# A change to a kernel

A Trainium2 kernel in raw Bass. Each change is traced through the code before it is run; then its result is given, and at the end why.

## The inputs

From the reference program:

~~~python
D_MODEL = 1024
BATCH = 1
SEQ = 256
DEPTH = 2
A_HEADS = 16
A_KV_HEADS = 4
A_HEAD_DIM = 64
A_REP = A_HEADS // A_KV_HEADS
IDX_HEADS = 8
IDX_DIM = 64
IDX_TOPK_MAX = 256
Q_BLOCK = 128
A_Q = A_HEADS * A_HEAD_DIM
A_KV = A_KV_HEADS * A_HEAD_DIM
A_IN = A_Q + 2 * A_KV + IDX_HEADS * IDX_DIM + IDX_DIM + IDX_HEADS
A_SPLITS = (A_Q, A_Q + A_KV, A_Q + 2 * A_KV, A_Q + 2 * A_KV + IDX_HEADS * IDX_DIM,
            A_Q + 2 * A_KV + IDX_HEADS * IDX_DIM + IDX_DIM)
B_HEADS = 4
B_DK = D_MODEL // 2 // B_HEADS
B_DV = D_MODEL // B_HEADS
B_GATE_RANK = 16
B_GATE_TAU = 16.0
B_CHUNK = 64
B_QK = B_HEADS * B_DK
B_V = B_HEADS * B_DV
B_IN = 2 * B_QK + 2 * B_V + B_GATE_RANK
B_SPLITS = (B_QK, 2 * B_QK, 2 * B_QK + B_V, 2 * B_QK + 2 * B_V)
D_FF = 4 * D_MODEL
ROPE_THETA = 500000.0
ROT_DIM = A_HEAD_DIM // 4
LN_EPS = 1e-5
RMS_EPS = 1e-6
DN_ALPHA = (2 * DEPTH) ** 0.25
DN_BETA = (8 * DEPTH) ** -0.25
N_A_LAYERS = (DEPTH + 1) // 2
N_B_LAYERS = DEPTH // 2
N_MIXERS = 2
def setup_inputs(seed=0):
    out = dict(first_inputs(seed))
    for name, value in second_inputs(seed + 1).items():
        if name != "x":
            out[name + "_2"] = value
    return out
def setup_inputs(seed=0):
    import zlib
    import numpy as np
    out = dict(_drawn_inputs(seed))
    spreads = {}
    factors = {'b_b_a': 7.078,
     'b_g_norm': 8.0,
     'mla_q_norm_2': 8.0,
     'mla_kv_norm_2': 8.0,
     'hgrn_lb_logits_2': 8.0,
     'hgrn_out_norm_2': 5.923}
    for name, (base, spread) in spreads.items():
        noise = np.random.default_rng([zlib.crc32(name.encode()), seed]).standard_normal(out[name].shape)
        drawn = base * np.exp(spread * noise) if base else spread * noise
        out[name] = __import__('jax').numpy.asarray(drawn.astype(out[name].dtype))
    for name, factor in factors.items():
        out[name] = (out[name] * factor).astype(out[name].dtype)
    return out
~~~

## The kernel

This version passes the check below. Parts that the changes do not touch are left out, as marked.

~~~python
from contextlib import ExitStack
import numpy as np
import concourse.bass as bass
from concourse import mybir
from concourse.alu_op_type import AluOpType as ALU
F32 = mybir.dt.float32
F32R = mybir.dt.float32r
I32 = mybir.dt.int32
ACT = mybir.ActivationFunctionType
AX_X = mybir.AxisListType.X
P = 128
SEQ = 256
# ... lines 13 to 51 left out
LEVELS = [128, 64, 32, 16, 8, 4, 2, 1]
# ... lines 53 to 56 left out
def build(nc, t, out):
    with ExitStack() as ctx:
        def sb(name, shape, dt=F32):
            return ctx.enter_context(nc.sbuf_tensor(name, shape, dt))
# ... lines 61 to 65 left out
        ps = ctx.enter_context(nc.psum_tensor("ps", [P, 8, 512], F32))
# ... lines 67 to 83 left out
        ident = sb("ident", [P, P])
# ... lines 85 to 99 left out
        masks = sb("masks", [P, 8, P])
        alowT = sb("alowT", [B_RANK, SEQ])
        def bank(b, n=512):
            return ps[:, b, 0:n]
        def banks(b, n):
            return ps[:, b : b + n, :].rearrange("p b c -> p (b c)")
        width = []
        source = []
        first = {}
# ... lines 109 to 171 left out
        square_chunks("hgrn_gate", t["hgrn_w_in_2"][0], 3072)
# ... lines 173 to 175 left out
        N_CHUNKS = len(width)
# ... lines 177 to 183 left out
        def _(sp):
# ... lines 185 to 187 left out
            for n in range(N_CHUNKS):
                if n == 1:
                    load_x(1)
                src, k, cols = source[n]
# ... lines 192 to 194 left out
                sp.dma_start(dst, src).then_inc(s[f"raw_landed{n % RING}"], 16)
# ... lines 196 to 202 left out
        ikw = sb("ikw", [P, TT, A_SMALL])
# ... lines 204 to 211 left out
        work = sb("work", [P, TT, 2, SEQ])
        top8 = sb("top8", [P, TT, 8])
# ... lines 214 to 218 left out
        negmax = sb("negmax", [P, 4, 4])
        rowsum = sb("rowsum", [P, TT, A_HEADS])
        rinv = sb("rinv", [P, TT, A_HEADS])
# ... lines 222 to 231 left out
        rot4 = sb("rot4", [P, 4, 256])
        q4 = [half(0, 0).rearrange("p (h n) -> p h n", h=4), half(0, 1).rearrange("p (h n) -> p h n", h=4)]
        k4 = [half(1, 0).rearrange("p (h n) -> p h n", h=4), half(1, 1).rearrange("p (h n) -> p h n", h=4)]
        g4 = [half(2, 0).rearrange("p (h n) -> p h n", h=4), half(2, 1).rearrange("p (h n) -> p h n", h=4)]
        expo = [half(3, 0), half(3, 1)]
        decayed = [half(7, 0), half(7, 1)]
# ... lines 238 to 243 stand in the diff
        gn = y[:, 0, :]
        gained = buf[3][:, :].rearrange("p (t c) -> p t c", t=TT)
        ss = sb("ss", [P, TT, 8])
        warm = sb("warm", [P, 1])
        ptok = buf[0][:, 0:512].rearrange("p (t c) -> p t c", t=TT)
# ... lines 249 to 265 left out
        PLACE = ((0, 1, 2, 3), (0, 2, 1, 3))
# ... lines 267 to 275 left out
        def step_bank(c, n_step):
            return 4 + 2 * (n_step % 2) if c == 0 else 2 + 2 * c + n_step % 2
# ... lines 278 to 282 left out
        def _(pool):
            n_step = [0]
            def step(ins):
                ins.then_inc(s["pool_step"], 1)
                n_step[0] += 1
                pool.wait_ge(s["pool_step"], n_step[0])
            g = nc.gpsimd
            step(g.memset(ident[:, :], 0.0))
            g.affine_select(out=ident[:, :], in_=ident[:, :], compare_op=ALU.not_equal, fill=1.0, base=0,
# ... lines 292 to 328 left out
            def note(ins):
                ins.then_inc(s["pool_step"], 1)
                n_step[0] += 1
            def rotate(v, n_heads, cos, sin, hd, tt, scratch, signal=None):
                c = cos[:, tt, :].unsqueeze(1).broadcast_to([P, n_heads, hd])
                sn = sin[:, tt, :].unsqueeze(1).broadcast_to([P, n_heads, hd])
                a, b, e, f = (scratch[:, q, 0 : n_heads * hd].rearrange("p (h d) -> p h d", h=n_heads) for q in range(4))
                t1, t2 = v[:, :, 0:hd], v[:, :, hd : 2 * hd]
                note(g.tensor_tensor(a, t1, c, ALU.mult))
                note(g.tensor_tensor(b, t2, sn, ALU.mult))
                note(g.tensor_tensor(e, t2, c, ALU.mult))
# ... lines 340 to 349 left out
            def rotate_both(v, n_heads):
                c, sn = (tb[:, :, :].unsqueeze(2).broadcast_to([P, TT, n_heads, ROT]) for tb in (cosA, sinA))
                a, b, e, f = (rot4[:, q, 0 : TT * n_heads * ROT].rearrange("p (t h d) -> p t h d", t=TT, h=n_heads) for q in range(4))
                t1, t2 = v[:, :, :, 0:ROT], v[:, :, :, ROT : 2 * ROT]
                note(g.tensor_tensor(a, t1, c, ALU.mult))
                note(g.tensor_tensor(b, t2, sn, ALU.mult))
                note(g.tensor_tensor(e, t2, c, ALU.mult))
                step(g.tensor_tensor(f, t1, sn, ALU.mult))
                note(g.tensor_tensor(t1, a, b, ALU.subtract))
# ... lines 359 to 363 left out
            rotate_both(ikw[:, :, 0:A_HD].unsqueeze(2), 1)
            for tt in range(TT):
                last = g.tensor_copy(ikdup[:, tt, :, :], ikw[:, tt, 0:A_HD].unsqueeze(1).broadcast_to([P, 2, A_HD]))
# ... lines 367 to 371 left out
            for tt in range(TT):
                g.tensor_copy(kdup[:, tt, :, :, :], kvi[:, tt, 0:256].rearrange("p (h d) -> p h d", d=A_HD).unsqueeze(2)
                              .broadcast_to([P, A_KV, 2, A_HD])).then_inc(s["k_rotated"], 1)
# ... lines 375 to 386 left out
            for m in range(1, 8):
                lv = LEVELS[m]
                v = masks[:, m - 1, :].rearrange("p (b e c) -> p b e c", e=2, c=lv)
                step(g.memset(masks[:, m - 1, :], 0.0))
                step(g.memset(v[:, :, 1, :], 1.0))
                step(g.affine_select(out=v[:, :, 1, :], in_=v[:, :, 1, :], compare_op=ALU.is_ge, fill=0.0, base=0,
# ... lines 393 to 399 stand in the diff
            roots(0)
            load_ln(1)
            roots(1)
            load_ln(2)
            for h in range(4):
                pool.dma_start(gn[:, 256 * h : 256 * h + 256], t["b_g_norm"][0].partition_broadcast(P)).then_inc(s["gn_landed"], 16)
# ... lines 406 to 423 left out
            pool.dma_start(ptok, t["p_2"][0, 0].rearrange("(t p) d -> p t d", p=P)).then_inc(s["p_landed"], 16)
            roots(4)
            load_ln(5)
            roots(5)
            load_ln(6)
            pool.wait_ge(s["src_ready"], ready(T_X7, 1))
# ... lines 430 to 435 stand in the diff
            pool.dma_start(ptok, t["p_2"][1, 0].rearrange("(t p) d -> p t d", p=P)).then_inc(s["p_landed"], 16)
            roots(6)
            load_ln(7)
            roots(7)
        @block.tensor
        def _(pe):
            mm = nc.tensor.matmul
            def head_rows(h):
                return slice(64 * (h % 2), 64 * (h % 2) + 64)
            def three(o, a, b, start, stop):
                mm(o, a[0], b[0], start=start, stop=False)
                mm(o, a[1], b[0], start=False, stop=False)
                return mm(o, a[0], b[1], start=False, stop=stop)
# ... lines 449 to 453 left out
            def rows(n, k, cols, k0, total_k, outs, src=(xh, xl), operand=None, within=None):
                w = weights(n, k, cols)
                for step, (part, w_part) in enumerate(((0, 0), (0, 1), (1, 0))):
                    for kk in range(k):
                        if operand and step != 1 and (kk == 0 or k0 + kk == KD // 2):
                            operand_ready(operand[0], operand[1], (k0 + kk) // (KD // 2), part)
                        for tt, cs, o in outs:
                            last = mm(o, src[part][:, k0 + kk, tt * P : (tt + 1) * P], w[w_part][:, kk, cs],
# ... lines 462 to 465 left out
            def operand_ready(j, tt, hf, part):
                pe.wait_ge(s["turn_lo" if part else "turn_hi"], 4 * j + 2 * tt + hf + 1)
            def by_rows(n, k, cols, k0, total_k, outs, src=(xh, xl)):
                take(n)
                rows(n, k, cols, k0, total_k, outs, src).then_inc(s["w_done"], 1)
            def by_halves(j, first_parts, held, half):
                for c in range(2):
                    for q, (n, part) in enumerate(held):
# ... lines 474 to 479 left out
                        last = part(c)
# ... lines 481 to 484 left out
            def to_norm(j, downs, slots, ready):
                def part(q, tt, c):
# ... lines 487 to 492 left out
                for q in range(len(downs)):
                    pe.wait_ge(s["h_lo"], ready[q])
                    take(downs[q])
                    for c in range(2):
                        last = part(q, 0, c)
                last.then_inc(s["acc_done"], 1)
                by_halves(j, [], [(downs[q], lambda c, q=q: part(q, 1, c)) for q in range(len(downs))], "half_done")
            def wide(base):
                return [(tt, slice(512 * c, 512 * c + 512), bank(base + 2 * tt + c)) for tt in range(TT) for c in range(2)]
# ... lines 502 to 516 left out
            def by_tile(j, src, n0, done, half, j_next, side=None):
                def part(q, c):
# ... lines 519 to 521 left out
                if j not in TURNED_BEFORE:
                    turn_tile(j, src, 0)
                for q in range(4):
                    if q == 3:
                        if side is not None:
                            pe.wait_ge(s["side_out"], side + 4)
                        turn_tile(j, src, 1)
# ... lines 529 to 531 left out
                if j_next is None:
                    for i in range(2, len(LAST_PARTS)):
# ... lines 534 to 536 left out
                        for q in range(4):
                            last = rows(n0 + q, 2, D, 2 * q, KD, [(tt, slice(c0, c1), bank(LAST_BANKS[i], c1 - c0))], operand=(j, 1))
# ... lines 539 to 542 left out
                else:
                    by_halves(j_next, [(n0, lambda c: part(0, c))], [(n0 + q, lambda c, q=q: part(q, c)) for q in range(1, 4)], half)
            def rows_chunk(j, n, tt, o, at=None, within=None):
                w = weights(n, KD, FG)
                for step, (part, w_part) in enumerate(((0, 0), (0, 1), (1, 0))):
                    for kk in range(KD):
                        if step != 1 and kk % (KD // 2) == 0:
                            operand_ready(j, tt, kk // (KD // 2), part)
                        last = mm(o, (xh, xl)[part][:, kk, P * tt : P * tt + P], w[w_part][:, kk, :],
# ... lines 552 to 585 left out
            def turn_tile(j, src, tt):
# ... lines 587 to 589 left out
                for hf in range(2):
                    if j > 0:
                        pe.wait_ge(s["src_ready"], ready(j, tt, hf, j in BY_HALF))
                    for q in range(4):
                        last = nc.tensor.transpose(ps[:, 4 + 2 * tt + hf, P * q : P * q + P],
                                                   src[:, tt, P * (4 * hf + q) : P * (4 * hf + q) + P], ident[:, :])
# ... lines 596 to 623 left out
            def ffn(layer):
# ... lines 625 to 627 left out
                for tt in range(TT):
                    for q in range(2):
                        last = nc.tensor.transpose(ps[:, 0, 256 * q + P * tt : 256 * q + P * tt + P], ptok[:, tt, P * q : P * q + P], ident[:, :])
# ... lines 631 to 653 left out
            def attention(units, score_mm, value, hd):
# ... lines 655 to 663 left out
                def turn_probs(u):
# ... lines 665 to 669 left out
                    for kt in range(nk):
                        for h in range(4):
                            src = logit4[u % 4][:, P * nk * PLACE[b][h] + P * kt : P * nk * PLACE[b][h] + P * kt + P]
                            last = nc.tensor.transpose(ps[:, probs_bank(u) + kt, P * h : P * h + P], src, ident[:, :])
                    last.then_inc(s["probs_turned"], 1)
                def values(u):
# ... lines 676 to 682 left out
                    for h in range(4):
                        o = ps[:, 6 + b, 256 * (g % 2) + hd * h : 256 * (g % 2) + hd * h + hd]
                        for kt in range(nk):
                            lhs = probT[:, u % 2, 512 * kt + P * h : 512 * kt + P * h + P]
                            for half_queries in (slice(0, 64), slice(64, P)):
                                last = mm(o[half_queries], lhs[:, half_queries], value(kt, 4 * g + h), start=(kt == 0), stop=(kt == nk - 1))
# ... lines 689 to 700 left out
            def parts_of(width):
                return [slice(at, at + width) for at in range(0, P, width)]
            def decay_steps(c, steps):
                w = int(c == 2)
                F = decayed[w].rearrange("p (h n) -> p h n", h=4)
                for n_step in steps:
                    pe.wait_ge(s[f"operands{c}"], max(n_step, 1))
                    if n_step >= 2 or (n_step == 1 and c > 0):
                        pe.wait_ge(s[f"picked{c}"], max(n_step - 1, 1))
                    b0 = step_bank(c, n_step)
                    for h in range(4):
                        if n_step == 8:
                            last = mm(ps[:, b0, P * h : P * h + P], k4[w][:, h, 0:P], F[:, h, P:SEQ], start=True, stop=True)
                            continue
# ... lines 715 to 736 stand in the diff
                        hv = slice(vcol0(c) + hd * h, vcol0(c) + hd * h + hd)
                        if tt == 0:
                            last = mm(o, own[:, h, 0, :], vtok[:, 0, hv], start=True, stop=True)
                        else:
                            mm(o, past[:, h, :], vtok[:, 0, hv], start=True, stop=False)
                            last = mm(o, own[:, h, 1, :], vtok[:, 1, hv], start=False, stop=True)
# ... lines 743 to 751 left out
            def keep_fed(n):
                for q in range(n):
                    nc.tensor.transpose(ps[:, 1, P * (q % 4) : P * (q % 4) + P], ident[:, :], ident[:, :])
# ... lines 755 to 759 left out
            for tt in range(TT):
                pe.wait_ge(s["turn_lo"], 2 * tt + 2)
                last = rows(first["dsa_iq"], 2, 512, 0, KD, [(tt, slice(0, 512), bank(2 + tt))])
            last.then_inc(s["w_done"], 1)
            for q in range(1, 4):
                by_rows(first["dsa_iq"] + q, 2, 512, 2 * q, KD, [(tt, slice(0, 512), bank(2 + tt)) for tt in range(TT)])
                if q == 1:
                    pe.wait_ge(s["vrow_landed"], 64)
                    nc.tensor.transpose(ps[:, 6, 0:V_ROWS], vrow[:, :], ident[0:V_ROWS, 0:V_ROWS]).then_inc(s["vrow_turned"], 1)
# ... lines 769 to 771 left out
            for part, (w_part, x_part) in enumerate(((0, xh), (1, xh), (0, xl))):
                for kk in range(KD):
                    last = mm(ps[0:A_SMALL, 0, 0:SEQ], w[w_part][:, kk, :], x_part[:, kk, :],
                              start=(part == 0 and kk == 0), stop=(part == 2 and kk == KD - 1))
# ... lines 776 to 778 left out
            rows(n, KD, FG, 0, KD, [(0, slice(0, FG), bank(4, FG))])
            pe.wait_ge(s["small_copied"], 1)
            for tt in range(TT):
                last = nc.tensor.transpose(ps[:, 1, A_SMALL * tt : A_SMALL * tt + A_SMALL], smallT[:, P * tt : P * tt + P], ident[0:A_SMALL, 0:A_SMALL])
            last.then_inc(s["small_turned"], 1)
            rows(n, KD, FG, 0, KD, [(1, slice(0, FG), bank(5, FG))]).then_inc(s["w_done"], 1)
# ... lines 785 to 792 left out
            for tt in range(TT):
                for q in range(4):
                    nc.tensor.transpose(ps[:, 6 + tt, P * q : P * q + P], kvi[:, tt, 512 + P * q : 512 + P * q + P], ident[:, :])
                last = nc.tensor.transpose(ps[:, 4 + tt, 0:P], ikdup[:, tt, :, :].rearrange("p e d -> p (e d)"), ident[:, :])
# ... lines 797 to 799 left out
            for u in range(0, len(INDEX_UNITS), 2):
# ... lines 801 to 804 left out
                for i in range(len(hs)):
                    for e in range(2):
                        h = INDEX_UNITS[u + e][1][i]
                        last = mm(ps[:, 4 + (u + e) % 4, n * i : n * i + n], iqT[head_rows(h), h // 2, b * P : b * P + P], ikT[head_rows(h), 0:n], start=True, stop=True)
# ... lines 809 to 812 left out
            for tt in range(TT):
                pe.wait_ge(s["k_rotated"], tt + 1)
                for g in range(A_KV):
                    last = nc.tensor.transpose(ps[:, 4 + tt, P * g : P * g + P], kdup[:, tt, g, :, :].rearrange("p e d -> p (e d)"), ident[:, :])
                last.then_inc(s["k_turned"], 1)
            by_rows(first["dsa_q"] + 3, 2, D, 6, KD, wide(0))
            by_rows(first["dsa_v"], KD, FG, 0, KD, [(tt, slice(0, FG), bank(6 + tt, FG)) for tt in range(TT)])
            def turn_queries(tt):
                pe.wait_ge(s["q_rotated"], tt + 1)
                for hf in range(2):
# ... lines 823 to 826 left out
                    for q in range(4):
                        last = nc.tensor.transpose(ps[:, 4 + 2 * tt + hf, P * q : P * q + P], qtok[:, tt, P * (4 * hf + q) : P * (4 * hf + q) + P], ident[:, :])
# ... lines 829 to 831 left out
            def dsa_scores(o, b, h, n):
                r = head_rows(h) if b == 1 else slice(0, P)
                return mm(o, qT[r, h // 2, b * P : b * P + P], kT[r, h // 4, h % 2, 0:n], start=True, stop=True)
# ... lines 835 to 841 left out
            for part, (w_part, x_part) in enumerate(((0, 0), (1, 0), (0, 1))):
                for kk in range(KD):
                    last = mm(ps[0:B_RANK, 0, 0:SEQ], w[w_part][:, kk, :], (xh, xl)[x_part][:, kk, :],
                              start=(part == 0 and kk == 0), stop=(part == 2 and kk == KD - 1))
# ... lines 846 to 849 left out
            for h in range(4):
                last = mm(ps[:, 6 + h // 2, 256 * (h % 2) : 256 * (h % 2) + 256], wa2[:, P * h : P * h + P], alowT[:, :], start=True, stop=True)
# ... lines 852 to 933 left out
            def turn_probs(u):
                b, g = MLA_UNITS[u]
                pe.wait_ge(s["m_exp"], u + 1)
                for kt in range(b + 1):
                    for i in range(4):
                        src = logit[:, u % 2, P * (b + 1) * PLACE[b][i] + P * kt : P * (b + 1) * PLACE[b][i] + P * kt + P]
# ... lines 940 to 1039 left out
            square_chunk(first["hgrn_gate"], 0, lambda: both_steps(HGRN_STEPS[4][0]))
# ... lines 1041 to 1043 left out
            gate_end(T_HGRN, first["hgrn_gate"])
# ... lines 1045 to 1048 left out
        def _(act):
            n_step = [0]
            n_hi = [0]
            a = nc.scalar
            def step(ins):
                ins.then_inc(s["act_step"], 1)
                n_step[0] += 1
                act.wait_ge(s["act_step"], n_step[0])
            def hi_part(n):
                slot, w = n % RING, width[n]
# ... lines 1059 to 1061 left out
                a.activation(whi[:, slot, 0:w], raw[:, slot, 0:w], ACT.Copy).then_inc(s["hi_done"], 1)
            def ahead(n):
                while n_hi[0] <= min(n + LEAD, N_CHUNKS - 1):
                    hi_part(n_hi[0])
                    n_hi[0] += 1
            def until(n):
                ahead(n - LEAD)
            def turned_tile(j, tt):
                for hf in range(2):
                    u = 2 * tt + hf
                    act.wait_ge(s["turned"], 4 * j + u + 1)
                    a.activation(xh[:, 4 * hf : 4 * hf + 4, P * tt : P * tt + P],
                                 bank(4 + u).rearrange("p (k n) -> p k n", k=4), ACT.Copy).then_inc(s["turn_hi"], 1)
            def squares(i, tt):
                act.wait_ge(s["mean_done"], TT * i + tt + 1)
                for c in range(2):
                    cs = slice(512 * c, 512 * c + 512)
# ... lines 1079 to 1081 left out
            def rows_copy(j, n_last, i, tt):
# ... lines 1083 to 1086 left out
                a.activation(staged[:, i, tt, :], ps[:, i + 2 * tt, 0:256], ACT.Copy).then_inc(s["rows_out"], 1)
# ... lines 1088 to 1100 left out
            def mlp(layer):
                up = lambda g: first[f"up{layer}.{g}"]
                j = (T_X1, T_X3)[layer]
                for g in range(MLP_GROUPS):
# ... lines 1105 to 1111 left out
                    else:
                        ahead(up(g))
                        act.wait_ge(s["h_full"], MLP_GROUPS * layer + g + 1)
                        a.activation(hh[:, slot, :], buf[2][:, 512 * slot : 512 * slot + 512], ACT.Copy).then_inc(s["h_hi"], 1)
# ... lines 1116 to 1122 left out
            def ffn(layer):
                gn_, un = (lambda g, c=c: first[f"{c}{layer}.{g}"] for c in "gu")
                j = (T_X5, T_X8)[layer]
                for g in range(FFN_GROUPS):
# ... lines 1127 to 1135 left out
                    if g == 0:
                        rows_copy(j, gn_(0) - 1, 1, 1)
                        act.wait_ge(s["p_turned"], layer + 1)
                        a.activation(hh[:, P_SLOT, :], bank(0), ACT.Copy).then_inc(s["p_hi"], 1)
# ... lines 1140 to 1142 left out
                    a.activation(hh[:, g % 3, :], prod, ACT.Copy).then_inc(s["h_hi"], 1)
# ... lines 1144 to 1149 left out
            def attention(units):
# ... lines 1151 to 1158 left out
                    last.then_inc(s["exp_done"], 1)
                def copies(u):
                    act.wait_ge(s["probs_turned"], u + 1)
                    a.activation(probT[:, u % 2, 0:512], bank(probs_bank(u)), ACT.Copy).then_inc(s["probT_act"], 1)
                exps(0)
                for u in range(n_units):
# ... lines 1165 to 1170 stand in the diff
                if n_pv:
                    act.wait_ge(s["ss_done"], n_pv)
                for m, c in enumerate(sets):
                    for h in range(4):
                        last = a.activation(rot4[:, h, P * m : P * m + hd], decay_out(c, tt, h, hd), ACT.Square,
                                            accum_out=ss[:, tt, 4 * m + h : 4 * m + h + 1])
# ... lines 1177 to 1194 left out
            def ple(layer, j):
# ... lines 1196 to 1198 left out
                for u in range(4):
# ... lines 1200 to 1205 left out
                    a.activation(side[:, u // 2, 512 * (u % 2) : 512 * (u % 2) + 512], bank(4 + u), ACT.Copy).then_inc(s["side_out"], 1)
# ... lines 1207 to 1210 left out
                if layer == 1:
                    for i, (tt, c0, c1) in enumerate(LAST_PARTS):
                        if i == 0:
                            act.wait_ge(s["gate_done"], 2)
                        elif 2 <= i < len(LAST_PARTS) - 1:
                            act.wait_ge(s["gate_half"], i)
                        elif i == len(LAST_PARTS) - 1:
# ... lines 1218 to 1241 left out
            a.activation(kvi[:, 0, 512:1024], bank(2), ACT.Copy).then_inc(s["iq_act"], 1)
            until(first["dsa_q"])
            act.wait_ge(s["w_done"], first["dsa_small"] + 1)
            a.activation(smallT[:, :], ps[0:A_SMALL, 0, 0:SEQ], ACT.Copy).then_inc(s["small_copied"], 1)
# ... lines 1246 to 1248 left out
            a.activation(ikw[:, :, :], bank(1, TT * A_SMALL).rearrange("p (t c) -> p t c", t=TT), ACT.Copy).then_inc(s["small_out"], 1)
            until(first["dsa_q"] + 1)
            act.wait_ge(s["w_done"], first["dsa_k"] + 1)
            a.activation(kvi[:, 0, 0:FG], bank(4, FG), ACT.Copy).then_inc(s["k_act"], 1)
            until(first["dsa_q"] + 3)
            for tt in range(TT):
                act.wait_ge(s["index_turned"], tt + 1)
                a.activation(iqT[:, :, P * tt : P * tt + P], bank(6 + tt).rearrange("p (k n) -> p k n", k=4), ACT.Copy).then_inc(s["indexT_done"], 1)
                a.activation(ikT[:, P * tt : P * tt + P], ps[:, 4 + tt, 0:P], ACT.Copy).then_inc(s["indexT_done"], 1)
# ... lines 1258 to 1264 left out
            for tt in range(TT):
                act.wait_ge(s["k_turned"], tt + 1)
                for e in range(2):
                    r = slice(64 * e, 64 * e + 64)
                    last = a.activation(kT[r, :, e, P * tt : P * tt + P], ps[r, 4 + tt, :].rearrange("p (k n) -> p k n", k=4), ACT.Copy)
# ... lines 1270 to 1272 left out
            for u in range(4):
                a.activation(qtok[:, u // 2, 512 * (u % 2) : 512 * (u % 2) + 512], bank(u), ACT.Copy).then_inc(s["q_out"], 1)
            until(first["dsa_o"] + 2)
            act.wait_ge(s["w_done"], first["dsa_v"] + 1)
            a.activation(kvi[:, 0, FG : 2 * FG], bank(6, FG), ACT.Copy).then_inc(s["v_act"], 1)
            for u in range(4):
                tt, hf = u // 2, u % 2
                act.wait_ge(s["q_turned"], u + 1)
                a.activation(qT[:, 4 * hf : 4 * hf + 4, P * tt : P * tt + P], bank(4 + u).rearrange("p (k n) -> p k n", k=4),
                             ACT.Copy).then_inc(s["qT_done"], 1)
# ... lines 1283 to 1289 left out
            def projected(q):
                dst = (q4[0] if q < 2 else k4[0])[:, 2 * (q % 2) : 2 * (q % 2) + 2, :].rearrange("p h n -> p (h n)")
                a.activation(dst, bank(4 + q % 2), ACT.Copy, scale=float(P**-0.5) if q < 2 else 1.0).then_inc(s["qk_out"], 1)
# ... lines 1293 to 1296 left out
            a.activation(alowT[:, :], ps[0:B_RANK, 0, 0:SEQ], ACT.Copy).then_inc(s["lowT_done"], 1)
# ... lines 1298 to 1310 left out
                act.wait_ge(s["w_done"], first["gla_k"] + q + 1)
                projected(2 + q)
                ahead(first["gla_k"] + q)
            act.wait_ge(s["gate_logs"], 1)
            a.activation(block_decays(0, 1), expo[1], ACT.Exp, scale=1.0 / 16.0).then_inc(s["gate_exps"], 1)
            act.wait_ge(s["gate_logs"], 2)
# ... lines 1317 to 1322 stand in the diff
                    act.wait_ge(s["w_done"], first["gla_v"] + 4)
                a.activation(vtok[:, u // 2, 512 * (u % 2) : 512 * (u % 2) + 512], bank(u), ACT.Copy).then_inc(s["v_out"], 1)
            decay_end(T_GLA, [0], 256, first["gla_r"], first["gla_o"])
            normed(2, first["gla_o"] + 3, T_X3)
            mlp(1)
            normed(3, first["mla_down"] - 1, T_X4)
            ahead(first["mla_down"] - 1)
            def latent_squares(p):
                tt, w0, w1 = LATENT_PARTS[p]
                for w in range(w0, w1):
                    last = a.activation(rot4[:, 2 * tt + w, :], latent_bank(tt, w), ACT.Square, accum_out=ss[:, tt, w : w + 1])
                last.then_inc(s["lat_squares"], 1)
            def latent_hi(p):
                act.wait_ge(s["latT_full"], p + 1)
                a.activation(operand_part(0, p), latent_part(lat, p), ACT.Copy).then_inc(s["latT_hi"], 1)
            def two_banks(dst, c, b0, signal):
                for u in range(2):
                    a.activation(dst[:, 4 * c + 2 * u : 4 * c + 2 * u + 2, :].rearrange("p h n -> p (h n)"), bank(b0 + u), ACT.Copy).then_inc(s[signal], 1)
            def query_parts(c):
                act.wait_ge(s["qr_turned"], c + 1)
                a.activation(qrT[:, 2 * c : 2 * c + 2, :].rearrange("p c (t n) -> p t c n", t=TT), bank(4 + c).rearrange("p (t c n) -> p t c n", t=TT, c=2),
                             ACT.Copy).then_inc(s["qrT_done"], 1)
# ... lines 1345 to 1352 left out
            def first_probs(u):
                act.wait_ge(s["m_turned"], u + 1)
                a.activation(probT[:, u % 2, 0:512], bank((1, 4, 1, 2)[u]), ACT.Copy).then_inc(s["m_probT_act"], 1)
# ... lines 1356 to 1366 left out
            a.activation(kr_columns, ps[0:M_ROPE, 3, 0:SEQ], ACT.Copy).then_inc(s["kr_copied"], 1)
# ... lines 1368 to 1376 left out
            for e in range(2):
                r = slice(64 * e, 64 * e + 64)
                last = a.activation(krT[r, e, :], ps[r, 6, 0:SEQ], ACT.Copy)
# ... lines 1380 to 1406 left out
            for w in range(2):
# ... lines 1408 to 1419 left out
                        rows_copy(T_X7, n_last, 1, 1)
                        ahead(n_last + 2)
                for q in range(2):
                    ahead(first[f"hgrn_q{w}"] + q)
                act.wait_ge(s["w_done"], first[f"hgrn_q{w}"] + 2)
                for q in range(2):
# ... lines 1426 to 1436 stand in the diff
            ple(1, T_X9)
        @block.vector
        def _(dve):
            n_step = [0]
            n_lo = [0]
            v = nc.vector
            def step(ins):
                ins.then_inc(s["dve_step"], 1)
                n_step[0] += 1
                dve.wait_ge(s["dve_step"], n_step[0])
            def lo_part(n):
                slot, w = n % RING, width[n]
                dve.wait_ge(s["hi_done"], n + 1)
                v.tensor_tensor(wlo[:, slot, 0:w], raw[:, slot, 0:w], whi[:, slot, 0:w].bitcast(F32), ALU.subtract).then_inc(s["lo_done"], 1)
            def ahead(n):
                while n_lo[0] <= min(n + LEAD, N_CHUNKS - 1):
                    lo_part(n_lo[0])
                    n_lo[0] += 1
# ... lines 1455 to 1465 left out
            def layer_norm(i, n_last, j):
                halves = [slice(0, 512), slice(512, D)]
# ... lines 1468 to 1561 left out
            def attention(units, bias_of, scale, heads):
                n_units = len(units)
                hd = D // heads
                def prepare(u):
# ... lines 1566 to 1572 left out
                    src = (banks(0, 1) if b == 0 else banks(2, 2)).rearrange("p (h n) -> p h n", h=4)
                    dst = logit4[u % 4][:, 0 : 4 * n].rearrange("p (h n) -> p h n", h=4)
                    bb = bias_of(b)[:, 0:n].unsqueeze(1).broadcast_to([P, 4, n])
                    v.scalar_tensor_tensor(dst, src, scale, bb, ALU.mult, ALU.add).then_inc(s["logit_read"], 1)
# ... lines 1577 to 1581 left out
                def output(u):
                    b, g = units[u]
                    hs = slice(4 * g - 4, 4 * g + 4)
# ... lines 1585 to 1587 left out
                    v.tensor_tensor(y[:, b, hd * (4 * g - 4) : hd * (4 * g + 4)].rearrange("p (h d) -> p h d", h=8), bank(6 + b).rearrange("p (h d) -> p h d", h=8),
                                    rinv[:, b, hs].unsqueeze(2).broadcast_to([P, 8, hd]), ALU.mult).then_inc(s["src_ready"], 1)
# ... lines 1590 to 1614 left out
            def advance(c, n_step):
                w, m = int(c == 2), LEVELS[8 - n_step]
                dve.wait_ge(s[f"step_done{c}"], n_step + 1)
                K, F, decays = k4[w].rearrange("p h n -> p (h n)"), decayed[w], block_decays(w, m)
                if m < 64:
                    nb = 512 // m
                    keys, queries = (ap.rearrange("p (b e n) -> p b e n", e=2, n=m) for ap in (K, F))
                    by = decays.rearrange("p (b e) -> p b e", e=2)
                    moved = ((keys[:, :, 0, :], by[:, :, 1:2].broadcast_to([P, nb, m])), (queries[:, :, 1, :], by[:, :, 0:1].broadcast_to([P, nb, m])))
                else:
                    keys, queries = (ap.rearrange("p (h t e n) -> p h t e n", t=TT, e=2, n=m) for ap in (K, F))
                    by = decays.rearrange("p (h t e) -> p h t e", t=TT, e=2)
                    moved = ((keys[:, :, 0, 0, :], by[:, :, 0, 1:2].broadcast_to([P, 4, m])), (queries[:, :, 1, 1, :], by[:, :, 1, 0:1].broadcast_to([P, 4, m])))
# ... lines 1628 to 1630 left out
            def pick(c, n_step):
                own, past = att_own[int(c == 2)], att_past[int(c == 2)]
                b0 = step_bank(c, n_step)
                dve.wait_ge(s[f"step_done{c}"], n_step + 1)
                if n_step >= 1:
                    dve.wait_ge(s[f"picked{c}"], n_step)
# ... lines 1637 to 1650 stand in the diff
                v.copy_predicated(queries, mk.unsqueeze(1).broadcast_to([P, 8, P // (2 * m), m]), src).then_inc(s[f"picked{c}"], 1)
            def decay_steps(c, steps):
                for n_step in steps:
                    if 1 <= n_step < 8:
                        advance(c, n_step)
                    pick(c, n_step)
            def root_and_gain(sets, hd, tt):
                r = small[:, 16 * tt + 8 : 16 * tt + 16]
                dve.wait_ge(s["decay_root"], TT * (len(sets) - 1) + tt + 1)
                for m, c in enumerate(sets):
                    for h in range(4):
                        cs = slice(vcol0(c) + hd * h, vcol0(c) + hd * h + hd)
                        last = v.scalar_tensor_tensor(gained[:, tt, cs], decay_out(c, tt, h, hd), r[:, 4 * m + h : 4 * m + h + 1], gn[:, cs], ALU.mult, ALU.mult)
                step(last)
            def gate_product(sets, tt):
                for hf in range(2):
                    cs = slice(512 * hf, 512 * hf + 512)
# ... lines 1668 to 1699 left out
            for w, (sn, cs, c0, n) in enumerate(((sinA, cosA, 0, ROT), (sinM, cosM, ROT, M_HALF))):
# ... lines 1701 to 1705 left out
                for part in (PI_A, PI_B, PI_C):
                    step(v.scalar_tensor_tensor(cs[:, :, :], sn[:, :, :], -part, cs[:, :, :], ALU.mult, ALU.add))
# ... lines 1708 to 1739 left out
            for u, (b, hs) in enumerate(INDEX_UNITS):
                dve.wait_ge(s["index_relu"], u + 1)
                n = P * (b + 1)
                for i, h in enumerate(hs):
# ... lines 1744 to 1747 left out
                    else:
                        ins = v.scalar_tensor_tensor(score[:, b, 0:n], rs, w, score[:, b, 0:n], ALU.mult, ALU.add)
# ... lines 1750 to 1777 left out
            dve.wait_ge(s["masks_done"], 1)
# ... lines 1779 to 1810 left out
            def prepare(u):
# ... lines 1812 to 1816 left out
                src = (banks(0, 1) if b == 0 else banks(2, 2)).rearrange("p (h n) -> p h n", h=4)
                dst = logit[:, u % 2, 0 : 4 * n].rearrange("p (h n) -> p h n", h=4)
                v.scalar_tensor_tensor(dst, src, M_SCALE, causal[:, b, 0:n].unsqueeze(1).broadcast_to([P, 4, n]), ALU.mult, ALU.add).then_inc(s["m_read"], 1)
# ... lines 1820 to 1825 left out
            def output(u):
# ... lines 1827 to 1830 left out
                v.tensor_tensor(y[:, b, 512 * g : 512 * g + 512].rearrange("p (h d) -> p h d", h=4), bank(6 + b).rearrange("p (h d) -> p h d", h=4),
                                rinv[:, b, 4 * g : 4 * g + 4].unsqueeze(2).broadcast_to([P, 4, P]), ALU.mult).then_inc(s["src_ready"], 1)
# ... lines 1833 to 1958 left out
def ready(j, tt, hf=1, by_half=False):
# ... lines 1960 to 1980 left out
~~~

## The check

Each version is built for the chip and then run in the instruction-level simulator with its race detector on. The run must end, and the outputs must be finite and agree with the reference within bounds. A version can fail by a data race, a semaphore race, a deadlock, NaN or inf, wrong values, a read of memory that it has not written, or a refusal by the build. The simulator fills memory that was never written with NaN and refuses most reads of bytes that still belong to an earlier tile.

## Change 1, to the kernel above

~~~diff
--- before.py
+++ after.py
@@ -238,6 +238,9 @@
         wa2 = buf[4][0:B_RANK, 1536:2048]
         att_own = [half(4, 0).rearrange("p (h e n) -> p h e n", h=4, e=2),
                    work.rearrange("p b e n -> p (b e n)").rearrange("p (h e n) -> p h e n", h=4, e=2)]
+        near_all = sb("near", [P, 2, 8, 32])
+        near = [near_all[:, w, :, :] for w in range(2)]
+        near_masks = sb("near_masks", [P, 6, 32])
         att_past = [half(4, 1)[:, 0:512].rearrange("p (h n) -> p h n", h=4), half(4, 1)[:, 512:1024].rearrange("p (h n) -> p h n", h=4)]
         vtok = buf[5][:, :].rearrange("p (t c) -> p t c", t=TT)
         gate = buf[6][:, :].rearrange("p (t c) -> p t c", t=TT)
@@ -393,7 +396,13 @@
                                      pattern=[[-2 * lv, P // (2 * lv)], [0, lv]], channel_multiplier=1))
                 step(g.affine_select(out=v[:, :, 1, :], in_=v[:, :, 1, :], compare_op=ALU.is_ge, fill=0.0, base=lv - 1,
                                      pattern=[[2 * lv, P // (2 * lv)], [0, lv]], channel_multiplier=-1))
-            g.tensor_copy(masks[:, 7, :], ident[:, :]).then_inc(s["masks_done"], 1)
+            step(g.tensor_copy(masks[:, 7, :], ident[:, :]))
+            for part in range(0, P, 32):
+                own = slice(part, part + 32)
+                step(g.tensor_copy(near_masks[own, 0:5, :], masks[own, 2:7, own]))
+                step(g.tensor_copy(near_masks[own, 5, :], masks[own, 7, own]))
+            step(g.memset(near[0], 0.0))
+            g.memset(near[1], 0.0).then_inc(s["masks_done"], 1)
             pool.wait_ge(s["src_ready"], ready(T_DSA, 1))
             pool.dma_start(wa2, t["b_w_a2"][0]).then_inc(s["wa2_landed"], 16)
             g.memset(att_own[0], 0.0).then_inc(s["att_zeroed"], 1)
@@ -430,6 +439,7 @@
             pool.dma_start(gn, t["hgrn_out_norm_2"][0].partition_broadcast(P)).then_inc(s["gn_landed"], 16)
             pool.wait_ge(s["rows_turned"], 2 * ROWS_AT[T_X7] + 2)
             note(g.memset(work[:, :, :, :], 0.0))
+            note(g.memset(near[0], 0.0))
             g.memset(att_own[0], 0.0).then_inc(s["att_zeroed"], 1)
             decay_roots([1, 2], P)
             pool.wait_ge(s["src_ready"], ready(T_HGRN, 1))
@@ -715,22 +725,28 @@
                         for tt in range(TT):
                             keys = k4[w][:, h, P * tt : P * tt + P]
                             if n_step == 0:
-                                o = ps[:, b0 + h // 2, 256 * (h % 2) + P * tt : 256 * (h % 2) + P * tt + P]
+                                o = ps[:, b0, 32 * (2 * h + tt) : 32 * (2 * h + tt) + 32]
                                 queries = q4[w][:, h, P * tt : P * tt + P]
                                 for part in parts_of(32):
-                                    last = mm(o[part, part], keys[:, part], queries[:, part], start=True, stop=True)
+                                    last = mm(o[part, :], keys[:, part], queries[:, part], start=True, stop=True)
+                            elif LEVELS[8 - n_step] <= 16:
+                                m = LEVELS[8 - n_step]
+                                o = ps[:, b0, 16 * (2 * h + tt) : 16 * (2 * h + tt) + 16].rearrange("p (b n) -> p b n", n=m)
+                                for part in parts_of(32):
+                                    queries = F[:, h, P * tt + part.start : P * tt + part.stop].rearrange("p (b e n) -> p b e n", e=2, n=m)[:, :, 1, :]
+                                    last = mm(o[part, :, :], keys[:, part], queries, start=True, stop=True)
                             else:
                                 m = LEVELS[8 - n_step]
                                 o = ps[:, b0, 64 * (2 * h + tt) : 64 * (2 * h + tt) + 64].rearrange("p (b n) -> p b n", n=m)
                                 queries = F[:, h, P * tt : P * tt + P].rearrange("p (b e n) -> p b e n", e=2, n=m)[:, :, 1, :]
-                                width = min(max(2 * m, 32), 64)
-                                for part in parts_of(width):
+                                for part in parts_of(64):
                                     own_blocks = slice(part.start // (2 * m), part.stop // (2 * m)) if m < 64 else slice(0, 1)
                                     last = mm(o[part, own_blocks], keys[:, part], queries[:, own_blocks], start=True, stop=True)
                     last.then_inc(s[f"step_done{c}"], 1)
             def decay_values(sets, hd, tt):
                 for c in sets:
                     pe.wait_ge(s[f"picked{c}"], 8 + tt)
+                    pe.wait_ge(s[f"near_placed{c}"], 1)
                     own, past = att_own[int(c == 2)], att_past[int(c == 2)]
                     for h in range(4):
                         o = decay_out(c, tt, h, hd)
@@ -1165,6 +1181,13 @@
                     if u + 1 < n_units:
                         exps(u + 1)
                     copies(u)
+            def place_near(c):
+                w = int(c == 2)
+                act.wait_ge(s[f"picked{c}"], 6)
+                for part in range(0, P, 32):
+                    own = slice(part, part + 32)
+                    last = a.activation(att_own[w].rearrange("p h t n -> p (h t) n")[own, :, own], near[w][own, :, :], ACT.Copy)
+                last.then_inc(s[f"near_placed{c}"], 1)
             def decay_squares(sets, hd, tt):
                 n_pv = TT * (len(sets) - 1) + tt
                 act.wait_ge(s["decay_pv"], n_pv + 1)
@@ -1317,6 +1340,7 @@
             a.activation(expo[0][:, 0:1008], expo[0][:, 0:1008], ACT.Exp, scale=1.0 / 16.0).then_inc(s["gate_exps"], 1)
             for q in range(4):
                 ahead(first["gla_v"] + q)
+            place_near(0)
             act.wait_ge(s["values0_done"], 1)
             for u in range(4):
                 if u == 2:
@@ -1426,11 +1450,13 @@
                     a.activation(q4[w][:, 2 * q : 2 * q + 2, :].rearrange("p h n -> p (h n)"), bank(q), ACT.Silu).then_inc(s["qk_out"], 1)
             for q in range(4):
                 ahead(first["hgrn_v"] + q)
+            place_near(1)
             act.wait_ge(s["values0_done"], 2)
             for u in range(4):
                 if u == 2:
                     act.wait_ge(s["w_done"], first["hgrn_v"] + 4)
                 a.activation(vtok[:, u // 2, 512 * (u % 2) : 512 * (u % 2) + 512], bank(u), ACT.Copy).then_inc(s["v_out"], 1)
+            place_near(2)
             decay_end(T_HGRN, [1, 2], P, first["hgrn_gate"], first["hgrn_o"])
             normed(6, first["hgrn_o"] + 3, T_X8)
             ffn(1)
@@ -1637,14 +1663,18 @@
                 if n_step == 8:
                     v.tensor_copy(past, bank(b0).rearrange("p (h n) -> p h n", h=4)).then_inc(s[f"picked{c}"], 1)
                     return
+                local = near[int(c == 2)]
                 if n_step == 0:
-                    mk = masks[:, 7, :].bitcast(I32).unsqueeze(1).broadcast_to([P, 2, P])
-                    for h in range(4):
-                        src = ps[:, b0 + h // 2, 256 * (h % 2) : 256 * (h % 2) + 256].rearrange("p (t n) -> p t n", t=2)
-                        last = v.copy_predicated(own[:, h, :, :], mk, src)
-                    last.then_inc(s[f"picked{c}"], 1)
+                    mk = near_masks[:, 5, :].bitcast(I32).unsqueeze(1).broadcast_to([P, 8, 32])
+                    v.copy_predicated(local, mk, bank(b0, 256).rearrange("p (g n) -> p g n", g=8)).then_inc(s[f"picked{c}"], 1)
                     return
                 m = LEVELS[8 - n_step]
+                if m <= 16:
+                    queries = local.rearrange("p g (b e n) -> p g b e n", e=2, n=m)[:, :, :, 1, :]
+                    mk = near_masks[:, 5 - n_step, :].rearrange("p (b e n) -> p b e n", e=2, n=m)[:, :, 1, :].bitcast(I32)
+                    src = bank(b0, P).rearrange("p (g b n) -> p g b n", g=8, n=m)
+                    v.copy_predicated(queries, mk.unsqueeze(1).broadcast_to([P, 8, 32 // (2 * m), m]), src).then_inc(s[f"picked{c}"], 1)
+                    return
                 queries = own.rearrange("p h t (b e n) -> p (h t) b e n", e=2, n=m)[:, :, :, 1, :]
                 mk = masks[:, 7 - n_step, :].rearrange("p (b e n) -> p b e n", e=2, n=m)[:, :, 1, :].bitcast(I32)
                 src = ps[:, b0, :].rearrange("p (g b n) -> p g b n", g=8, n=m)
~~~

### Trace

1. Hunks in order.
 - Allocation: new `near_all` [P,2,8,32], viewed as `near[0]` and `near[1]`, and `near_masks` [P,6,32].
 - Pool setup: eight stepped copies of diagonal mask blocks, then memsets of both `near` halves. `masks_done` moves to the last memset.
 - Pool, later: one more memset of `near[0]` before the second `att_zeroed`.
 - PE `decay_steps`: step 0 packs 32 columns per (h, tt), levels 1 to 16 pack 16 columns, and levels 32 and 64 keep 64. `decay_values` gains a wait on `near_placed{c}`.
 - ACT: new `place_near(c)`, waiting for `picked{c}` >= 6 and writing the diagonal blocks of `att_own[w]`. It is called for c=0, 1 and 2.
 - DVE `pick`: steps 0 to 5 write `near[w]`; steps 6 and 7 still write `own`; step 8 still writes `past`.

2. Level numbering: m = LEVELS[8-n_step] gives n_step 1→1, 2→2, 3→4, 4→8, 5→16, 6→32, 7→64. Steps 0 to 5 are therefore the local ones, six picks in all, each incrementing `picked{c}` once. `picked{c}` >= 6 means that pick 5 has completed and `near[w]` is final.

3. Do the masks match? `masks[:, m-1]` holds LEVELS[m], so indices 2..6 hold levels 16, 8, 4, 2, 1. `masks[own, 2:7, own]` puts them in near index 0..4. Index 5-n_step gives 4 (level 1) at n_step 1, 2 (level 4) at n_step 3, and 0 (level 16) at n_step 5. The identity goes to index 5, from `masks[own,7,own]`, which has ones at equal local indices. The starts 0, 32, 64, 96 are aligned. Each copy is a `step`, so the wait separates it from its producer, as the Trainium skill's GPSIMD page demands between Q7 cores. All six mask slots are filled on all four partition groups before `masks_done`.

4. PSUM shapes at step 0: g = 2h+tt runs from 0 to 7, and columns 32g..32g+31 end at 256. For each part the matmul writes 32 key partitions by 32 query columns, and four parts fill 128 partitions. The reader `bank(b0, 256)` with g=8 reads exactly those. At n_step 3 (m=4) `o` has 16 columns as b=4, n=4, while F's 32 queries split as b=4, e=2, n=4 with e=1 taken, giving [4,4]. At n_step 5 (m=16) both are [1,16]. The reader takes 8*16=128 columns, all written. Each matmul has start and stop set, so clearing bits in a bank and quadrant loses no open partial sum.

5. Steps 6 and 7: the old width expression gave min(max(64,32),64)=64 and min(max(128,32),64)=64. `parts_of(64)` agrees.

6. Is `near` zero before use? Its first zeroing precedes `masks_done`, and DVE has `dve.wait_ge(s["masks_done"], 1)`. For c=1, `near[0]` is cleared again before the `att_own[0]` memset that raises `att_zeroed`. Each Q7 core works through the queue in order and completion needs all eight, so the later memset's signal covers the same cores' earlier memset. `near[1]` is used only for c=2 and keeps its first zeroing. The DVE wait on `att_zeroed` is in lines left out. The earlier reader, `place_near(0)`, precedes `decay_values` for c=0 through `near_placed0`, long before the T_X7 wait.

7. Are the values complete? `near` holds level 0 plus levels 1..16, all inside a 32x32 diagonal block. `place_near` copies each block to `[own, :, own]` for all eight (h, t) groups: shape [32,8,32] on both sides, SBUF to SBUF, fp32, legal for ScalarE. Levels 32 and 64 lie off the diagonal blocks. The final numbers would match if the two writers do not disturb each other.

8. Who else writes `att_own` while ACT places? `place_near` has one guard:
`act.wait_ge(s[f"picked{c}"], 6)`.
On DVE, picks 6 and 7 go on to
`queries = own.rearrange("p h t (b e n) -> p (h t) b e n", e=2, n=m)[:, :, :, 1, :]`
`v.copy_predicated(queries, ...)`.
At n_step 6, m=32: the destination covers all 128 partitions and columns 32..63 and 96..127 of each group. ACT's block for part=32 is partitions 32..63, columns 32..63, inside that destination. Part=96 overlaps likewise. At n_step 7, m=64: columns 64..127 on all partitions contain ACT's blocks for part=64 and part=96.

9. Does something order them? Pick 6 waits for `step_done{c}` >= 7 and `picked{c}` >= 6; neither is raised by ACT's placement. PE's step 6 waits for `operands{c}` and `picked{c}` >= 5, and step 7 for `picked{c}` >= 6. None waits for `near_placed{c}`. The only wait on it is in `decay_values`, after `picked{c}` >= 8+tt, which orders both writers before the reader but not against each other. ACT starts on the same event that lets pick 6 pass, so ACT's four copies can run beside pick 6 or pick 7.

10. Could the mask make the overlap disjoint? The level-32 mask is nonzero only for keys in the even 32-block, with queries in the odd one. Partition 40, column 40 has mask zero, so the stored numbers should survive. The instruction's destination pattern still names that element, and the masking depends on data. A detector that goes by operand regions sees two engines writing the same bytes with no semaphore between them. The Trainium skill does not say how a predicated copy treats masked bytes.

11. Could indirect ordering help? One route is weight chunks: ACT calls `ahead` before `place_near(0)` and `place_near(1)`, so those `hi_done` signals come earlier and cannot order a pick after the placement. Chunks prepared after it could do so, if steps 6 and 7 sit behind them on PE or DVE. The step schedules (`HGRN_STEPS`, the calls for c=0) and `LEAD` are left out. Three sets would all have to be covered by that accident.

12. Remaining places. `near_placed{c}` is raised once per c, by the last ACT copy. ACT completes its strict queue in order, so wait value 1 is met only by that increment. The creation of entries in `s` is left out. Deadlock: picks 0 to 5 do not need `v_out`, and hi parts through gla_v+3+LEAD are issued before `place_near(0)`, so no cycle shows. New space is 2048+768=2816 bytes per partition; the total cannot be formed.

13. Weighing: masks, packing, zeroing and final values agree. The one fault found is the unordered overlap between ACT's diagonal copies and DVE's predicated copies at steps 6 and 7 in `att_own`. It shows as a race report rather than wrong numbers. What could still clear it is an ordering in the unprinted schedule, or a detector that ignores masked elements. The forecast is a data race on `att_own`, most likely first for c=0.

Verdict before the run: it fails with a data race (chance of passing: 30 in 100).

### Result

The version failed with a data race.

~~~text
RaceCondition: Single-core race (core 0)
WRITE(buf4) without proper synchronization with prior op WRITE(buf4) which is Activation instruction #198, but this WRITE is only synchronized with Activation instructions through #195.
Prior Instruction I-9437 : ACT Activation out=[dt.float32@buf4_set+65568:[[2048, 32], [128, 8], [1, 32]]] in=[dt.float32@near_set+16384:[[512, 32], [1, 256]], 0, 1, 0] func=ActivationFunctionType.Copy 
Current Instruction I-10912 : DVE CopyPredicated wait:S[picked0]>=6 out=[dt.float32@buf4_set+32:[[2048, 128], [64, 16], [1, 32]]] in=[dt.int32@masks_set+160:[[1024, 128], [0, 8], [64, 2], [1, 32]], dt.float32@ps_set+2048:[[4096, 128], [1, 512]]]  update:S[picked0]++1
~~~

## Trying a fix

Step 8 found this fault. Output offset 65568 is ACT's copy for part=32, at partition 32, column 32; the DVE write at +32, shape [64,16],[1,32], is pick 6 over all 128 partitions. Narrowing picks 6 and 7 to their key partitions separates the writers without reordering queues.

~~~diff
--- before.py
+++ after.py
@@ -1679,5 +1679,8 @@
                 mk = masks[:, 7 - n_step, :].rearrange("p (b e n) -> p b e n", e=2, n=m)[:, :, 1, :].bitcast(I32)
                 src = ps[:, b0, :].rearrange("p (g b n) -> p g b n", g=8, n=m)
-                v.copy_predicated(queries, mk.unsqueeze(1).broadcast_to([P, 8, P // (2 * m), m]), src).then_inc(s[f"picked{c}"], 1)
+                for b in range(P // (2 * m)):
+                    keys = slice(2 * m * b, 2 * m * b + m)
+                    last = v.copy_predicated(queries[keys, :, b, :], mk[keys, b, :].unsqueeze(1).broadcast_to([m, 8, m]), src[keys, :, b, :])
+                last.then_inc(s[f"picked{c}"], 1)
             def decay_steps(c, steps):
                 for n_step in steps:
~~~

Pick 6 now writes partitions 0..31 at columns 32..63 and 64..95 at 96..127; pick 7 writes 0..63 at 64..127. No diagonal block is touched, and every nonzero mask element is kept. One increment per pick remains, and no wait is added. The risks are a detector that ignores partition ranges, and a race or deadlock for c=1 or c=2 that the first stop hid. A pass is likely. Chance of passing: 77 in 100.

The patched version passed the check.

The pass shows no race between the narrowed picks 6 and 7 and `place_near` for any of the three sets, with values within bounds. Whether the unpatched picks also raced for c=1 and c=2 was not seen, because the first run stopped at c=0 and part of the schedule is left out. The patched version was not run on a chip. It cures the fault: the writers share no element, and nothing of the change or the overlap of engines is given up. Pick 6 becomes two instructions. Pick 7's overlap rests on the code; no run tested its part alone.

## Why change 1 failed

Two engines that write one buffer need an order by semaphores, direct or through other engines, wherever their destination patterns share an element. The checker compares the operands' regions and takes no account of the predicate. Before the change, DVE alone copied the picked scores into `att_own`, with `picked{c}` between one pick and the next.

Harm on a chip is unclear: the masks of levels 32 and 64 are zero over ACT's blocks, and the kernel's code does not show whether a predicated copy rewrites masked elements with old data. If it leaves them alone, the unpatched picks stored the same values, and the narrowing only makes the destination patterns say so.

The trace in hindsight. The forecast was right. Steps 8 and 9 decided it, and both hold. The failure settled step 10's doubt: the checker goes by the operand's region and ignores the mask. It settled step 11's for c = 0, since no left-out schedule ordered that pair. The pass of the patched version bears out what the first stop had left untested: the masks, the packing and the zeroing in steps 3 to 7, and step 12's finding that no cycle shows, since the calls of `place_near` kept their places.

To carry over, for a buffer in SBUF: when part of its writing moves to another engine, order the new writer against every remaining writer whose destination pattern covers those elements, even where a predicate masks them out, or narrow the patterns until they share none; ordering both before the final reader is not enough.
